# A change to a kernel

A Trainium2 kernel in Tile for eight cores. Each change is traced through the code before it is run; then its result is given, and at the end why.

## The inputs

From the reference program:

~~~python
D_MODEL = 1024
BATCH = 1
SEQ = 2048
DEPTH = 1
MIX_WIDTH = D_MODEL
GLA_WIDTH = MIX_WIDTH // 2
GLA_HEADS = 4
GLA_DV = GLA_WIDTH // GLA_HEADS
GLA_DK = GLA_DV // 2
GLA_KEY_WIDTH = GLA_HEADS * GLA_DK
GATE_RANK = 16
GATE_TAU = 16.0
CHUNK = 64
FNET_WIDTH = MIX_WIDTH - GLA_WIDTH
FNET_GROUPS = 4
FNET_GDIM = FNET_WIDTH // FNET_GROUPS
LN_EPS = 1e-5
RMS_EPS = 1e-6
DEEPNORM_ALPHA = (2.0 * DEPTH) ** 0.25
DEEPNORM_BETA = (8.0 * DEPTH) ** -0.25
_SPLITS = [GLA_KEY_WIDTH,
           GLA_KEY_WIDTH,
           GLA_WIDTH,
           GATE_RANK,
           GATE_RANK,
           GLA_WIDTH,
           FNET_WIDTH,
           FNET_WIDTH]
IN_WIDTH = sum(_SPLITS)
_OFFSETS = list(np.cumsum(_SPLITS)[:-1])
kernel_name = "hybrid_gla_fnet_deepnorm_encoder"
_drawn_inputs = setup_float32
def setup_float32(seed: int = 0) -> dict:
    key = jax.random.key(0)
    ks = jax.random.split(key, 12)
    x = jax.random.normal(ks[0], (BATCH, SEQ, D_MODEL), jnp.float32)
    w_in = jax.random.normal(ks[1], (DEPTH, D_MODEL, IN_WIDTH), jnp.float32) * D_MODEL ** -0.5
    v0, v1 = 2 * GLA_KEY_WIDTH, 2 * GLA_KEY_WIDTH + GLA_WIDTH
    w_in = w_in.at[:, :, v0:v1].multiply(DEEPNORM_BETA)
    w_gate_up_fwd = jax.random.normal(ks[2], (DEPTH, GATE_RANK, GLA_KEY_WIDTH), jnp.float32) * GATE_RANK ** -0.5
    b_gate_fwd = jax.random.normal(ks[3], (DEPTH, GLA_KEY_WIDTH), jnp.float32) * 0.1
    w_gate_up_bwd = jax.random.normal(ks[4], (DEPTH, GATE_RANK, GLA_KEY_WIDTH), jnp.float32) * GATE_RANK ** -0.5
    b_gate_bwd = jax.random.normal(ks[5], (DEPTH, GLA_KEY_WIDTH), jnp.float32) * 0.1
    gla_norm_g = 1.0 + 0.02 * jax.random.normal(ks[6], (DEPTH, GLA_WIDTH), jnp.float32)
    w_fnet = jax.random.normal(ks[7], (DEPTH, FNET_GROUPS, FNET_GDIM, FNET_GDIM), jnp.float32) * FNET_GDIM ** -0.5
    w_out = jax.random.normal(ks[8], (DEPTH, MIX_WIDTH, D_MODEL), jnp.float32) * (MIX_WIDTH ** -0.5 * DEEPNORM_BETA)
    ln_g = 1.0 + 0.02 * jax.random.normal(ks[9], (DEPTH, D_MODEL), jnp.float32)
    ln_b = 0.02 * jax.random.normal(ks[10], (DEPTH, D_MODEL), jnp.float32)
    return {"x": x, "w_in": w_in, "w_gate_up_fwd": w_gate_up_fwd, "b_gate_fwd": b_gate_fwd,
            "w_gate_up_bwd": w_gate_up_bwd, "b_gate_bwd": b_gate_bwd, "gla_norm_g": gla_norm_g,
            "w_fnet": w_fnet, "w_out": w_out, "ln_g": ln_g, "ln_b": ln_b}
def setup_float32(seed=0):
    import zlib
    import numpy as np
    out = dict(_drawn_inputs(seed))
    spreads = {}
    factors = {'w_gate_up_fwd': 4.062,
     'b_gate_fwd': 8.0,
     'w_gate_up_bwd': 3.977,
     'b_gate_bwd': 8.0,
     'gla_norm_g': 8.0,
     'ln_g': 2.85,
     'ln_b': 2.921}
    for name, (base, spread) in spreads.items():
        noise = np.random.default_rng([zlib.crc32(name.encode()), seed]).standard_normal(out[name].shape)
        drawn = base * np.exp(spread * noise) if base else spread * noise
        out[name] = __import__('jax').numpy.asarray(drawn.astype(out[name].dtype))
    for name, factor in factors.items():
        out[name] = (out[name] * factor).astype(out[name].dtype)
    return out
def setup_inputs():
    return {k: jnp.asarray(v).astype(jnp.bfloat16) for k, v in setup_float32(0).items()}
~~~

## The kernel

This version passes the check below. Lines that stand in the diff are not repeated here, as marked.

~~~python
import numpy as np
# ... lines 2 to 7 stand in the diff
ALU = mybir.AluOpType
NPBF = ml_dtypes.bfloat16
# ... lines 10 to 29 stand in the diff
        "SC": np.sin(2 * np.pi * s * t / 128),
        "O1": np.full((128, 128), 1.0 / 128),
    }
    off, o = {}, 0
    for k, v in parts.items():
        off[k] = o
        o += v.shape[1]
    return np.concatenate(list(parts.values()), 1).astype(NPBF), off
def _core_tables():
# ... lines 39 to 53 stand in the diff
    x, w_in, w_out = ins["x"], ins["w_in"], ins["w_out"]
    out = outs[0]
    cst_np, co = _shared_consts()
    ctab_np = _core_tables()
    cst_d = nc.inline_tensor(cst_np, name="cst_tab")
    ctab_d = nc.inline_tensor(ctab_np, name="core_tab")
    pid = nc.sync.partition_id()
    NCST = cst_np.shape[1]
    NTAB = ctab_np.shape[2]
    with tc.sbuf_pool(name="sb", bufs=1) as sb, tc.psum_pool(name="pp", bufs=8) as pp:
        def ps(shape, dtype=F32):
# ... lines 65 to 93 stand in the diff
        nc.gpsimd.dma_start(out=w2[32:33, 0:256], in_=ins["b_gate_fwd"][0:1, :])
# ... lines 95 to 108 stand in the diff
        eps_l = T([128, 1], F32, name="eps_l")
# ... lines 110 to 153 stand in the diff
            p = ps([128, 512])
            mm(p[:], lhsT=gT[:, t * 128:(t + 1) * 128], rhs=w2[:], start=True, stop=True)
            y = sb.tile([128, 512], F32, name="gy", tag="f512", bufs=4)
            nc.vector.tensor_scalar(y[:], p[:], -40.0, None, op0=ALU.max)
            nc.scalar.activation(y[:], y[:], AF.Exp, scale=-1.0)
            nc.scalar.activation(y[:], y[:], AF.Ln, bias=1.0)
# ... lines 160 to 340 stand in the diff
            mm(pm[:].rearrange("p a i -> p (a i)"), lhsT=C("O1"), rhs=o2[:], start=True, stop=True)
            rr = sb.tile([128, 2, 256], F32, name="rr", tag="f512", bufs=4)
            nc.scalar.activation(rr[:], pm[:], AF.Ln, bias=eps_r[:])
            nc.scalar.activation(rr[:], rr[:], AF.Exp, scale=-0.5)
# ... lines 345 to 397 stand in the diff
~~~

## The check

Each version is built for the chip and then run in the instruction-level simulator with its race detector on. The run must end, and the outputs must be finite and agree with the reference within bounds. A version can fail by a data race, a semaphore race, a deadlock, NaN or inf, wrong values, a read of memory that it has not written, or a refusal by the build. The simulator fills memory that was never written with NaN and refuses most reads of bytes that still belong to an earlier tile. Tile gives a tile its slot at its first write; tiles of one tag take their slots in the order in which the code first writes them, while other ready work may be reordered; a deadlock over slots is found when the kernel is built. The race detector takes semaphore waits and drains, with what follows from them, as order. Queue order serves between TensorE's matmuls and transposes, except in the row-tile case below; on another engine it does not order a compute instruction's write after an earlier compute instruction's read, whatever the distance. It also counts as data races, when nothing orders them, two engines on one PSUM bank and 32-partition quadrant, reads included; two matmuls from different row tiles of one tiling mode into one bank and quadrant; and two Pool instructions in which different Q7 cores both read or both write the same 16 partitions, the cores being counted from each operand's start partition. A wait on an engine's compute instruction covers its earlier compute instructions. Most reads of SBUF or PSUM bytes last written under another tensor's name are refused, padding included.

## Change 1, to the kernel above

~~~diff
--- before.py
+++ after.py
@@ -2,6 +2,7 @@
 import ml_dtypes
 import concourse.bass as bass
 from concourse import mybir
+from concourse.replica_groups import get_cc_xor_peer_info
 BF = mybir.dt.bfloat16
 F32 = mybir.dt.float32
 AF = mybir.ActivationFunctionType
@@ -10,20 +11,20 @@
 S, D = 2048, 1024
 GROUPS = [list(range(8))]
 ALPHA = 2.0 ** 0.25
+KN = 129
 def input_shard_spec():
     return {}
 def _shared_consts():
     r = np.arange(128)
     i_ = np.eye(128)
-    j_ = i_[::-1]
     s, t = r[:, None], r[None, :]
     f = -1.0 / 16.0
     parts = {
-        "A": np.concatenate([i_, i_], 1),
-        "B": np.concatenate([j_, -j_], 1),
+        "I": i_,
+        "J": i_[::-1],
+        "ON": np.full((128, 128), f),
         "TF": np.concatenate([(s <= t) * 1.0 - (s <= 63), (s <= t) * 1.0, (s > t) * 1.0], 1) * f,
         "TB": np.concatenate([(s >= t) * 1.0 - (s >= 64), (s >= t) * 1.0, (s < t) * 1.0], 1) * f,
-        "ON": np.full((128, 128), f),
         "MF": (s < t) * 1.0 + 2.0 * (s == t),
         "MB": (s > t) * 1.0,
         "CC": np.cos(2 * np.pi * s * t / 128),
@@ -39,15 +40,14 @@
     n = np.arange(1024) + 0.5
     tabs = []
     for c in range(8):
-        k = np.arange(256) + 256 * c
+        k = np.arange(KN) + 128 * c
         th = 2 * np.pi * n[:, None] * k[None, :] / S
-        cs = np.cos(th).reshape(8, 128, 256).transpose(1, 0, 2).reshape(128, 2048)
-        sn = np.sin(th).reshape(8, 128, 256).transpose(1, 0, 2).reshape(128, 2048)
-        al = 0.5 * np.cos(np.pi * k / S)[None].repeat(128, 0)
-        be = 0.5 * np.sin(np.pi * k / S)[None].repeat(128, 0)
-        cp = np.arange(8)
-        cm = np.stack([cp < c, cp < c, cp > c, cp > c], 1).reshape(1, 32).repeat(128, 0)
-        tabs.append(np.concatenate([al, be, cm, cs, sn], 1))
+        cs = np.cos(th).reshape(8, 128, KN).transpose(1, 0, 2)
+        sn = np.sin(th).reshape(8, 128, KN).transpose(1, 0, 2)
+        ko = np.concatenate([k[0:128], k[128:0:-1]])
+        al = np.cos(np.pi * ko / S)[None].repeat(128, 0)
+        be = np.sin(np.pi * ko / S)[None].repeat(128, 0)
+        tabs.append(np.concatenate([cs.reshape(128, -1), sn.reshape(128, -1), al, be], 1))
     return np.stack(tabs).astype(NPBF)
 def kernel(tc, ins, outs):
     nc = tc.nc
@@ -65,29 +65,26 @@
             return pp.tile(shape, dtype, tag="ps", name="ps")
         def T(shape, dtype=BF, name=None):
             return sb.tile(shape, dtype, name=name)
+        nc.scalar.preload_act_table_set("natural_log_exp_and_others")
         cst = T([128, NCST], name="cst")
-        xa = T([128, D], name="xa")
-        xb = T([128, D], name="xb")
-        xo = T([128, 2, D], name="xo")
+        xab = T([128, 2, D], name="xab")
+        wvg = T([128, 8, 544], name="wvg")
         wbig = sb.tile([128, 4, 8, 512], BF, name="wbig", tag="big")
-        wu, wqk, wv, wzf = (wbig[:, i] for i in range(4))
-        wgz = T([128, 8, 544], name="wgz")
+        wqk, wu, wzg, wzf = (wbig[:, i] for i in range(4))
         wo = T([128, 8, D], name="wo")
         w2 = T([33, 512], name="w2")
         wf = T([128, 512], name="wf")
-        tab = T([128, 544], name="tab")
-        dft = T([128, 4096], name="dft")
+        tab = T([128, NTAB], name="tab")
         lng = T([128, D], name="lng")
         lnb = T([128, D], name="lnb")
         gg = T([128, 4], name="gg")
-        def win(c0, c1):
-            return w_in[0, :, c0:c1].rearrange("(a p) c -> p a c", p=128)
-        nc.sync.dma_start(out=xa[:], in_=x[0, bass.ds(pid * 128, 128), :])
-        nc.sync.dma_start(out=xb[:], in_=x[0, bass.ds(pid * (-128) + 1920, 128), :])
+        def win(c0, c1, a0=0, a1=8):
+            return w_in[0, a0 * 128:a1 * 128, c0:c1].rearrange("(a p) c -> p a c", p=128)
         nc.scalar.dma_start(out=cst[:], in_=cst_d[:, :])
-        nc.sync.dma_start(out=wu, in_=win(1568, 2080))
-        nc.sync.dma_start(out=xo[:], in_=x[0, bass.ds(pid * 256, 256), :].rearrange("(t p) d -> p t d", p=128))
-        nc.scalar.dma_start(out=wgz[:], in_=win(1024, 1568))
+        nc.sync.dma_start(out=xab[:, 0, :], in_=x[0, bass.ds(pid * 128, 128), :])
+        nc.sync.dma_start(out=xab[:, 1, :], in_=x[0, bass.ds(pid * (-128) + 1920, 128), :])
+        nc.sync.dma_start(out=wvg[:, 0:4], in_=win(512, 1056, 0, 4))
+        nc.sync.dma_start(out=wvg[:, 4:8], in_=win(512, 1056, 4, 8))
         nc.gpsimd.memset(w2[:], 0.0)
         nc.gpsimd.dma_start(out=w2[0:16, 0:256], in_=ins["w_gate_up_fwd"][0, :, :])
         nc.gpsimd.dma_start(out=w2[16:32, 256:512], in_=ins["w_gate_up_bwd"][0, :, :])
@@ -95,14 +92,14 @@
         nc.gpsimd.dma_start(out=w2[32:33, 256:512], in_=ins["b_gate_bwd"][0:1, :])
         nc.gpsimd.dma_start(out=gg[:], in_=ins["gla_norm_g"][0, :].rearrange("(h p) -> p h", p=128))
         nc.sync.dma_start(out=wqk, in_=win(0, 512))
-        nc.scalar.dma_start(out=wv, in_=win(512, 1024))
-        nc.gpsimd.dma_start(out=wf[:].rearrange("p (g d) -> p g d", g=4), in_=ins["w_fnet"][0].rearrange("g c d -> c g d"))
-        nc.sync.dma_start(out=tab[:], in_=ctab_d[bass.ds(pid, 1), :, 0:544].rearrange("o p f -> p (o f)"))
-        nc.sync.dma_start(out=dft[:], in_=ctab_d[bass.ds(pid, 1), :, 544:NTAB].rearrange("o p f -> p (o f)"))
-        nc.scalar.dma_start(out=wzf, in_=win(2080, 2592))
+        nc.sync.dma_start(out=wu, in_=win(1568, 2080))
+        nc.sync.dma_start(out=wzg, in_=win(1056, 1568))
+        nc.sync.dma_start(out=wzf, in_=win(2080, 2592))
+        nc.sync.dma_start(out=wf[:].rearrange("p (g d) -> p g d", g=4), in_=ins["w_fnet"][0].rearrange("g c d -> c g d"))
+        nc.sync.dma_start(out=tab[:], in_=ctab_d[bass.ds(pid, 1), :, :].rearrange("o p f -> p (o f)"))
         nc.sync.dma_start(out=wo[:], in_=w_out[0].rearrange("(a p) d -> p a d", p=128))
-        nc.gpsimd.dma_start(out=lng[:], in_=ins["ln_g"][0, :].partition_broadcast(128))
-        nc.gpsimd.dma_start(out=lnb[:], in_=ins["ln_b"][0, :].partition_broadcast(128))
+        nc.sync.dma_start(out=lng[:], in_=ins["ln_g"][0, :].partition_broadcast(128))
+        nc.sync.dma_start(out=lnb[:], in_=ins["ln_b"][0, :].partition_broadcast(128))
         def C(name, lo=0, n=128):
             return cst[:, co[name] + lo: co[name] + lo + n]
         eps_r = T([128, 1], F32, name="eps_r")
@@ -110,44 +107,22 @@
         nc.vector.memset(eps_r[:], 1e-6)
         nc.vector.memset(eps_l[:], 1e-5)
         mm = nc.tensor.matmul
-        xeo = T([128, 8, 256], name="xeo")
-        for i in range(4):
-            p = ps([128, 2, 256])
-            for j in range(2):
-                d = 2 * i + j
-                mm(p[:, j, :], lhsT=xa[:, d * 128:(d + 1) * 128], rhs=C("A", 0, 256), start=True, stop=False)
-                mm(p[:, j, :], lhsT=xb[:, d * 128:(d + 1) * 128], rhs=C("B", 0, 256), start=False, stop=True)
-            if i % 2 == 0:
-                nc.vector.tensor_copy(xeo[:, 2 * i:2 * i + 2, :], p[:])
-            else:
-                nc.scalar.copy(xeo[:, 2 * i:2 * i + 2, :], p[:])
-        umine = T([128, 1024], name="umine")
-        for e in range(2):
-            p = ps([128, 512])
-            for d in range(8):
-                mm(p[:], lhsT=xeo[:, d, e * 128:(e + 1) * 128], rhs=wu[:, d, :], start=d == 0, stop=d == 7)
-            if e == 0:
-                nc.vector.tensor_copy(umine[:, 0:512], p[:])
-            else:
-                nc.scalar.copy(umine[:, 512:1024], p[:])
-        uall = T([128, 8, 1024], name="uall")
-        with tc.collective(replica_groups=GROUPS, shared_outs=[uall[:]], sems=1) as cc:
-            inc = cc.remote_dma_broadcast_einops(uall[:], umine[:], remote_sem=cc.sems[0], repeat="R p f -> S p R f")
-            cc.wait_inc(cc.sems[0], inc, acquire=[uall[:]])
         xT = T([128, 8, 256], name="xT")
         for t in range(2):
             p = ps([128, 8, 128], BF)
             for d in range(8):
-                nc.tensor.transpose(p[:, d, :], xo[:, t, d * 128:(d + 1) * 128], C("A"))
+                nc.tensor.transpose(p[:, d, :], xab[:, t, d * 128:(d + 1) * 128], C("I"))
             if t == 0:
                 nc.vector.tensor_copy(xT[:, :, 0:128], p[:])
             else:
                 nc.scalar.copy(xT[:, :, 128:256], p[:])
+        xTr = T([128, 8, 128], name="xTr")
+        nc.gpsimd.tensor_copy(xTr[:], xT[:, :, 255:127:-1])
         gT = T([33, 256], name="gT")
         nc.gpsimd.memset(gT[32:33, :], 1.0)
         p = ps([32, 256])
         for d in range(8):
-            mm(p[:], lhsT=wgz[:, d, 0:32], rhs=xT[:, d, :], start=d == 0, stop=d == 7)
+            mm(p[:], lhsT=wvg[:, d, 512:544], rhs=xT[:, d, :], start=d == 0, stop=d == 7)
         nc.vector.tensor_copy(gT[0:32, :], p[:])
         L = []
         for t in range(2):
@@ -160,181 +135,186 @@
             l = T([128, 512], name=f"L{t}")
             nc.vector.scalar_tensor_tensor(l[:], p[:], -1.0, y[:], op0=ALU.mult, op1=ALU.max)
             L.append(l)
-        qT = T([128, 2, 2, 128], name="qT")
-        kT = T([128, 2, 2, 128], name="kT")
+        v = []
+        for t in range(2):
+            p = ps([128, 512])
+            for d in range(8):
+                mm(p[:], lhsT=xT[:, d, t * 128:(t + 1) * 128], rhs=wvg[:, d, 0:512], start=d == 0, stop=d == 7)
+            vt = T([128, 512], name=f"v{t}")
+            nc.scalar.copy(vt[:], p[:])
+            v.append(vt)
         def projT(w, c0):
             p = ps([128, 2, 256])
             for j in range(2):
                 for d in range(8):
                     mm(p[:, j, :], lhsT=w[:, d, c0 + j * 128:c0 + (j + 1) * 128], rhs=xT[:, d, :], start=d == 0, stop=d == 7)
             return p
+        qT = T([128, 2, 2, 128], name="qT")
+        kT = T([128, 2, 2, 128], name="kT")
         p = projT(wqk, 256)
         nc.vector.tensor_copy(kT[:].rearrange("p a t i -> p a (t i)"), p[:])
-        p = projT(wqk, 0)
-        nc.vector.tensor_scalar(qT[:].rearrange("p a t i -> p a (t i)"), p[:], 0.125, None, op0=ALU.mult)
-        v = []
-        for t in range(2):
-            p = ps([128, 512])
-            for d in range(8):
-                mm(p[:], lhsT=xT[:, d, t * 128:(t + 1) * 128], rhs=wv[:, d, :], start=d == 0, stop=d == 7)
-            vt = T([128, 512], name=f"v{t}")
-            nc.scalar.copy(vt[:], p[:])
-            v.append(vt)
         pk = ps([128, 2, 2, 128], BF)
         for t in range(2):
             for a in range(2):
-                nc.tensor.transpose(pk[:, t, a, :], kT[:, a, t, :], C("A"))
-        kd = []
-        for t in range(2):
-            p = ps([128, 512])
-            mm(p[:, 0:256], lhsT=C("TF", 256), rhs=L[t][:, 0:256], start=True, stop=t == 1)
-            if t == 0:
-                mm(p[:, 0:256], lhsT=C("ON"), rhs=L[1][:, 0:256], start=False, stop=True)
-            mm(p[:, 256:512], lhsT=C("TB", 256), rhs=L[t][:, 256:512], start=True, stop=t == 0)
-            if t == 1:
-                mm(p[:, 256:512], lhsT=C("ON"), rhs=L[0][:, 256:512], start=False, stop=True)
-            en = sb.tile([128, 2, 256], BF, name="en", tag="en", bufs=2)
-            nc.scalar.activation(en[:].rearrange("p a b -> p (a b)"), p[:], AF.Exp)
-            kt = T([128, 2, 256], name=f"kd{t}")
-            for a in range(2):
-                nc.vector.tensor_tensor(kt[:, a, :], pk[:, t].rearrange("p a i -> p (a i)"), en[:, a, :], op=ALU.mult)
-            kd.append(kt)
-        kvmine = T([128, 520], name="kvmine")
-        pt = ps([128, 4])
+                nc.tensor.transpose(pk[:, t, a, :], kT[:, a, t, :], C("I"))
+        send = T([128, 8, 2, 66], name="send")
+        pt = ps([128, 4, 2])
         for dr in range(2):
             for a in range(2):
                 for t in range(2):
-                    mm(pt[:, dr * 2 + a:dr * 2 + a + 1], lhsT=L[t][:, dr * 256 + a * 128:dr * 256 + (a + 1) * 128],
-                       rhs=C("ON", 0, 1), start=t == 0, stop=t == 1)
-        nc.vector.tensor_copy(kvmine[:, 512:516], pt[:])
-        nc.vector.tensor_tensor(kvmine[:, 516:520], pt[:], kvmine[:, 512:516], op=ALU.subtract)
-        p = ps([128, 4, 128])
+                    s = t if dr == 0 else 1 - t
+                    mm(pt[:, dr * 2 + a, s:s + 1], lhsT=L[t][:, dr * 256 + a * 128:dr * 256 + (a + 1) * 128],
+                       rhs=C("ON", 0, 1), start=True, stop=True)
+        dec = T([128, 4, 2], F32, name="dec")
+        nc.scalar.activation(dec[:], pt[:], AF.Exp)
+        s5 = send[:].rearrange("p (e h) s f -> p e h s f", h=2)
+        for vh in range(2):
+            nc.vector.tensor_copy(s5[:, :, vh, :, 64], dec[:])
+            nc.vector.tensor_tensor(s5[:, :, vh, :, 65], dec[:], s5[:, :, vh, :, 64], op=ALU.subtract)
+        for t in range(2):
+            p = ps([128, 512])
+            mm(p[:, 0:256], lhsT=C("TF", 256), rhs=L[t][:, 0:256], start=True, stop=True)
+            mm(p[:, 256:512], lhsT=C("TB", 256), rhs=L[t][:, 256:512], start=True, stop=True)
+            en = sb.tile([128, 2, 256], BF, name="en", tag="en", bufs=2)
+            nc.scalar.activation(en[:].rearrange("p a b -> p (a b)"), p[:], AF.Exp)
+            kd = sb.tile([128, 2, 256], BF, name="kd", tag="kd", bufs=2)
+            nc.vector.tensor_tensor(kd[:], pk[:, t].rearrange("p a i -> p (a i)").unsqueeze(1).broadcast_to([128, 2, 256]), en[:], op=ALU.mult)
+            p = ps([128, 2, 4, 64])
+            for dr in range(2):
+                for h in range(4):
+                    r0 = 64 * (h % 2)
+                    mm(p[r0:r0 + 64, dr, 2 * (h // 2):2 * (h // 2) + 2, :].rearrange("p a f -> p (a f)"), lhsT=kd[:, dr, h * 64:(h + 1) * 64],
+                       rhs=v[t][:, h * 128:(h + 1) * 128], start=True, stop=True)
+            nc.vector.tensor_copy(send[:, 0:4, t, 0:64], p[:, 0])
+            nc.scalar.copy(send[:, 4:8, 1 - t, 0:64], p[:, 1])
+        recv = T([128, 8, 2, 66], name="recv")
+        with tc.collective(replica_groups=GROUPS, shared_outs=[recv[:]], sems=1) as cc:
+            inc = cc.remote_dma_broadcast_einops(recv[:].rearrange("p r s f -> p r (s f)"), send[:].rearrange("p r s f -> p r (s f)"),
+                                                 remote_sem=cc.sems[0], rearrange="R P S F -> S P R F")
+            cc.wait_inc(cc.sems[0], inc, acquire=[recv[:]])
+        pA = ps([128, 512])
+        for d in range(8):
+            mm(pA[:], lhsT=xT[:, d, 0:128], rhs=wu[:, d, :], start=d == 0, stop=d == 7)
+        ua = T([128, 512], F32, name="ua")
+        nc.scalar.copy(ua[:], pA[:])
+        pB = ps([128, 512])
+        for d in range(8):
+            mm(pB[:], lhsT=xTr[:, d, :], rhs=wu[:, d, :], start=d == 0, stop=d == 7)
+        umine = T([128, 1024], name="umine")
+        nc.vector.tensor_tensor(umine[:, 0:512], ua[:], pB[:], op=ALU.add)
+        nc.vector.tensor_tensor(umine[:, 512:1024], ua[:], pB[:], op=ALU.subtract)
+        uall = T([128, 8, 1024], name="uall")
+        with tc.collective(replica_groups=GROUPS, shared_outs=[uall[:]], sems=1) as cc:
+            inc = cc.remote_dma_broadcast_einops(uall[:], umine[:], remote_sem=cc.sems[0], repeat="R p f -> S p R f")
+            cc.wait_inc(cc.sems[0], inc, acquire=[uall[:]])
+        dsum = T([128, 8, 2], F32, name="dsum")
+        nc.vector.tensor_tensor(dsum[:], recv[:, :, :, 64], recv[:, :, :, 65], op=ALU.add)
+        st = T([128, 16, 64], F32, name="st")
+        back = T([128, 8, 2, 64], name="back")
+        nc.vector.memset(st[:, 0, :], 0.0)
+        order = [(r, 0) for r in range(8)] + [(r, 1) for r in range(7, -1, -1)]
+        for i in range(15):
+            r, s = order[i]
+            nc.vector.scalar_tensor_tensor(st[:, i + 1, :], st[:, i, :], dsum[:, r, s:s + 1], recv[:, r, s, 0:64], op0=ALU.mult, op1=ALU.add)
+            if i == 6:
+                nc.scalar.copy(back[:, :, 0, :], st[:, 0:8, :])
+        nc.scalar.copy(back[:, :, 1, :], st[:, 15:7:-1, :])
+        Sin = T([128, 8, 2, 64], name="Sin")
+        with tc.collective(replica_groups=GROUPS, shared_outs=[Sin[:]], sems=1) as cc:
+            inc = cc.remote_dma_broadcast_einops(Sin[:].rearrange("p r s f -> p r (s f)"), back[:].rearrange("p r s f -> p r (s f)"),
+                                                 remote_sem=cc.sems[0], rearrange="R P S F -> S P R F")
+            cc.wait_inc(cc.sems[0], inc, acquire=[Sin[:]])
+        p = projT(wqk, 0)
+        nc.vector.tensor_scalar(qT[:].rearrange("p a t i -> p a (t i)"), p[:], 0.125, None, op0=ALU.mult)
+        Adiag, qS = [[None, None], [None, None]], []
         for dr in range(2):
-            for h in range(4):
-                r0 = 64 * (h % 2)
-                for t in range(2):
-                    mm(p[r0:r0 + 64, dr * 2 + h // 2, :], lhsT=kd[t][:, dr, h * 64:(h + 1) * 64],
-                       rhs=v[t][:, h * 128:(h + 1) * 128], start=t == 0, stop=t == 1)
-        nc.vector.tensor_copy(kvmine[:, 0:512], p[:].rearrange("p a b -> p (a b)"))
-        kvall = T([128, 8, 520], name="kvall")
-        with tc.collective(replica_groups=GROUPS, shared_outs=[kvall[:]], sems=1) as cc:
-            inc = cc.remote_dma_broadcast_einops(kvall[:], kvmine[:], remote_sem=cc.sems[0], repeat="R p f -> S p R f")
-            cc.wait_inc(cc.sems[0], inc, acquire=[kvall[:]])
-        Adiag, Aoff, qS, kws, qos = [[None, None], [None, None]], [None, None], [], [], []
-        for dr in range(2):
-            ex = T([128, 2, 2, 3, 128], name=f"ex{dr}")
+            ex = T([128, 2, 2, 2, 128], name=f"ex{dr}")
             nx = T([128, 2, 2, 128], name=f"nx{dr}")
             for t in range(2):
+                p = ps([128, 2, 256])
                 for a in range(2):
-                    p = ps([128, 384])
-                    mm(p[:], lhsT=L[t][:, dr * 256 + a * 128:dr * 256 + (a + 1) * 128],
-                       rhs=C("TB" if dr else "TF", 0, 384), start=True, stop=True)
-                    nc.scalar.activation(ex[:, a, t].rearrange("p k i -> p (k i)"), p[:], AF.Exp)
-                    nc.scalar.activation(nx[:, a, t, :], p[:, 0:128], AF.Exp, scale=-1.0)
+                    mm(p[:, a, :], lhsT=L[t][:, dr * 256 + a * 128:dr * 256 + (a + 1) * 128],
+                       rhs=C("TB" if dr else "TF", 0, 256), start=True, stop=True)
+                nc.scalar.activation(ex[:, t].rearrange("p a k i -> p a (k i)"), p[:], AF.Exp)
+                nc.scalar.activation(nx[:, t], p[:, :, 0:128], AF.Exp, scale=-1.0)
             qm = T([128, 2, 2, 128], name=f"qm{dr}")
             km = T([128, 2, 2, 128], name=f"km{dr}")
             qs = T([128, 2, 2, 128], name=f"qs{dr}")
-            qo = T([128, 2, 128], name=f"qo{dr}")
-            kw = T([128, 2, 128], name=f"kw{dr}")
-            tq, tk = (1, 0) if dr == 0 else (0, 1)
-            nc.vector.tensor_tensor(qm[:], qT[:], ex[:, :, :, 0, :], op=ALU.mult)
-            nc.vector.tensor_tensor(km[:], kT[:], nx[:], op=ALU.mult)
-            nc.vector.tensor_tensor(qs[:, :, tk, :], qT[:, :, tk, :], ex[:, :, tk, 1, :], op=ALU.mult)
-            nc.vector.tensor_tensor(qo[:], qT[:, :, tq, :], ex[:, :, tq, 1, :], op=ALU.mult)
-            nc.vector.tensor_tensor(kw[:], kT[:, :, tk, :], ex[:, :, tk, 2, :], op=ALU.mult)
-            edge = 127 if dr == 0 else 0
-            for a in range(2):
-                nc.vector.tensor_scalar(qs[:, a, tq, :], qo[:, a, :], ex[:, a, tk, 1, edge:edge + 1], None, op0=ALU.mult)
+            for t in range(2):
+                nc.vector.tensor_tensor(qm[:, t], qT[:, :, t, :], ex[:, t, :, 0, :], op=ALU.mult)
+                nc.vector.tensor_tensor(km[:, t], kT[:, :, t, :], nx[:, t], op=ALU.mult)
+                nc.vector.tensor_tensor(qs[:, t], qT[:, :, t, :], ex[:, t, :, 1, :], op=ALU.mult)
             qS.append(qs)
-            kws.append(kw)
-            qos.append(qo)
             m = C("MB" if dr else "MF").unsqueeze(1).broadcast_to([128, 4, 128])
             for j in range(2):
                 r = slice(64 * j, 64 * j + 64)
                 p = ps([128, 2, 2, 128])
                 for t in range(2):
                     for a in range(2):
-                        mm(p[:, t, a, :], lhsT=km[r, a, t, :], rhs=qm[r, a, t, :], start=True, stop=True)
+                        mm(p[:, t, a, :], lhsT=km[r, t, a, :], rhs=qm[r, t, a, :], start=True, stop=True)
                 A = T([128, 2, 2, 128], name=f"A{dr}{j}")
                 nc.vector.tensor_tensor(A[:].rearrange("p t a i -> p (t a) i"), p[:].rearrange("p t a i -> p (t a) i"), m, op=ALU.mult)
                 Adiag[dr][j] = A
-        for j in range(2):
-            r = slice(64 * j, 64 * j + 64)
-            p = ps([128, 2, 2, 128])
-            for dr in range(2):
-                for a in range(2):
-                    mm(p[:, dr, a, :], lhsT=kws[dr][r, a, :], rhs=qos[dr][r, a, :], start=True, stop=True)
-            A = T([128, 2, 2, 128], name=f"Ao{j}")
-            nc.scalar.copy(A[:], p[:])
-            Aoff[j] = A
-        def silu2(p, dst):
-            th = sb.tile([128, 2, 256], F32, name="th", tag="f512", bufs=4)
-            nc.scalar.activation(th[:], p[:], AF.Tanh, scale=0.5)
-            nc.vector.scalar_tensor_tensor(dst, th[:], 1.0, p[:], op0=ALU.add, op1=ALU.mult)
-        gh = T([128, 4], F32, name="gh")
-        nc.vector.tensor_scalar(gh[:], gg[:], 0.5, None, op0=ALU.mult)
+        nc.scalar.preload_act_table_set("silu_and_others")
         szg = T([128, 4, 256], name="szg")
         for i in range(2):
-            p = projT(wgz, 32 + i * 256)
-            silu2(p, szg[:, 2 * i:2 * i + 2, :])
-            for j in range(2):
-                h = 2 * i + j
-                nc.vector.tensor_scalar(szg[:, h, :], szg[:, h, :], gh[:, h:h + 1], None, op0=ALU.mult)
+            p = projT(wzg, i * 256)
+            nc.scalar.activation(szg[:, 2 * i:2 * i + 2, :], p[:], AF.Silu)
+        nc.vector.tensor_tensor(szg[:], szg[:], gg[:].unsqueeze(2).broadcast_to([128, 4, 256]), op=ALU.mult)
         szf = T([128, 4, 2, 256], name="szf")
-        ab = tab[:, 0:512].rearrange("p (a k) -> p a k", a=2)
+        ab = tab[:, 16 * KN:16 * KN + 512].rearrange("p (a k) -> p a k", a=2)
         for i in range(2):
             p = projT(wzf, i * 256)
             s = sb.tile([128, 2, 256], BF, name="sf", tag="sf", bufs=2)
-            silu2(p, s[:])
+            nc.scalar.activation(s[:], p[:], AF.Silu)
             for j in range(2):
                 nc.vector.tensor_tensor(szf[:, 2 * i + j], s[:, j, :].unsqueeze(1).broadcast_to([128, 2, 256]), ab, op=ALU.mult)
-        cm = tab[:, 512:544].rearrange("p (c a) -> p c a", a=4)
-        tf = [T([128, 16, 2], F32, name=f"tf{i}") for i in range(3)]
-        tb = [T([128, 16, 2], F32, name=f"tb{i}") for i in range(3)]
-        for i in range(3):
-            nc.gpsimd.memset(tf[i][:], 0.0)
-            nc.gpsimd.memset(tb[i][:], 0.0)
-        tot = T([128, 8, 4], F32, name="tot")
-        nc.vector.tensor_tensor(tot[:], kvall[:, :, 512:516], kvall[:, :, 516:520], op=ALU.add)
-        nc.vector.tensor_tensor(tf[0][:, 0:8, :], tot[:, :, 0:2], cm[:, :, 0:2], op=ALU.mult)
-        nc.vector.tensor_tensor(tb[0][:, 8:16, :], tot[:, :, 2:4], cm[:, :, 2:4], op=ALU.mult)
-        gx = T([128, 8, 4], F32, name="gx")
-        nc.vector.tensor_tensor(tf[1][:, 0:8, :], tf[0][:, 1:9, :], tf[0][:, 2:10, :], op=ALU.add)
-        nc.vector.tensor_tensor(tf[2][:, 0:8, :], tf[1][:, 0:8, :], tf[1][:, 2:10, :], op=ALU.add)
-        nc.vector.tensor_tensor(gx[:, :, 0:2], tf[2][:, 0:8, :], tf[2][:, 4:12, :], op=ALU.add)
-        nc.vector.tensor_tensor(tb[1][:, 8:16, :], tb[0][:, 7:15, :], tb[0][:, 6:14, :], op=ALU.add)
-        nc.vector.tensor_tensor(tb[2][:, 8:16, :], tb[1][:, 8:16, :], tb[1][:, 6:14, :], op=ALU.add)
-        nc.vector.tensor_tensor(gx[:, :, 2:4], tb[2][:, 8:16, :], tb[2][:, 4:12, :], op=ALU.add)
-        gw = T([128, 8, 4], F32, name="gw")
-        nc.scalar.activation(gw[:], gx[:], AF.Exp)
-        nc.vector.tensor_tensor(gw[:], gw[:], cm, op=ALU.mult)
-        acc = T([128, 4, 128], F32, name="acc")
-        Sin = T([128, 4, 128], name="Sin")
-        for i in range(7):
-            for dp in range(4):
-                c = i if dp < 2 else i + 1
-                src = kvall[:, c, dp * 128:(dp + 1) * 128]
-                dst = Sin if i == 6 else acc
-                if i == 0:
-                    nc.vector.tensor_scalar(dst[:, dp, :], src, gw[:, c, dp:dp + 1], None, op0=ALU.mult)
-                else:
-                    nc.vector.scalar_tensor_tensor(dst[:, dp, :], src, gw[:, c, dp:dp + 1], acc[:, dp, :], op0=ALU.mult, op1=ALU.add)
         mix = T([128, 8, 256], name="mix")
+        m1 = T([128, 512], name="m1")
+        m2 = T([128, 512], name="m2")
+        nm2 = T([128, 512], name="nm2")
+        p = ps([128, 512])
+        mm(p[:], lhsT=C("CC"), rhs=wf[:], start=True, stop=True)
+        nc.scalar.activation(m1[:], p[:], AF.Copy, scale=1.0 / 512)
+        p = ps([128, 512])
+        mm(p[:], lhsT=C("SC"), rhs=wf[:], start=True, stop=True)
+        nc.scalar.activation(m2[:], p[:], AF.Copy, scale=1.0 / 512)
+        nc.scalar.activation(nm2[:], p[:], AF.Copy, scale=-1.0 / 512)
+        dv = tab[:, 0:16 * KN].rearrange("p (e a k) -> p e a k", e=2, a=8)
+        for g in range(4):
+            p = ps([128, 2, KN])
+            for e in range(2):
+                for a in range(8):
+                    mm(p[:, e, :], lhsT=uall[:, a, e * 512 + g * 128:e * 512 + (g + 1) * 128], rhs=dv[:, e, a, :], start=a == 0, stop=a == 7)
+            rt = sb.tile([128, 2, KN], BF, name="rt", tag="rt", bufs=2)
+            nc.scalar.copy(rt[:], p[:])
+            gs = slice(g * 128, (g + 1) * 128)
+            p2 = ps([128, 2, 2, 128])
+            fw, bw = slice(0, 128), slice(128, 0, -1)
+            first = True
+            for q, s, sl, mo in ((0, 0, fw, nm2), (0, 1, bw, m2), (1, 0, fw, m2), (1, 1, bw, nm2)):
+                mm(p2[:, q, s, :], lhsT=m1[:, gs], rhs=rt[:, q, sl], start=True, stop=False)
+                mm(p2[:, q, s, :], lhsT=mo[:, gs], rhs=rt[:, 1 - q, sl], start=False, stop=True)
+            yt = sb.tile([128, 2, 256], BF, name="yt", tag="yt", bufs=2)
+            nc.vector.tensor_tensor(yt[:], p2[:].rearrange("p q s i -> p q (s i)"), szf[:, g], op=ALU.mult)
+            nc.vector.tensor_tensor(mix[:, 4 + g, :], yt[:, 0, :], yt[:, 1, :], op=ALU.add)
+        nc.scalar.preload_act_table_set("natural_log_exp_and_others")
         for j in range(2):
             po = ps([128, 2, 256])
             r = slice(64 * j, 64 * j + 64)
+            first = True
             for a in range(2):
                 h = 2 * a + j
-                vh = [v[t][:, h * 128:(h + 1) * 128] for t in range(2)]
-                mm(po[:, a, 0:128], lhsT=vh[0], rhs=Adiag[0][j][:, 0, a, :], start=a == 0, stop=False)
-                mm(po[:, a, 0:128], lhsT=vh[0], rhs=Adiag[1][j][:, 0, a, :], start=False, stop=False)
-                mm(po[:, a, 128:256], lhsT=vh[0], rhs=Aoff[j][:, 0, a, :], start=False, stop=False)
-                mm(po[:, a, 128:256], lhsT=vh[1], rhs=Adiag[0][j][:, 1, a, :], start=False, stop=False)
-                mm(po[:, a, 128:256], lhsT=vh[1], rhs=Adiag[1][j][:, 1, a, :], start=False, stop=False)
-                mm(po[:, a, 0:128], lhsT=vh[1], rhs=Aoff[j][:, 1, a, :], start=False, stop=False)
+                for t in range(2):
+                    for dr in range(2):
+                        mm(po[:, a, t * 128:(t + 1) * 128], lhsT=v[t][:, h * 128:(h + 1) * 128], rhs=Adiag[dr][j][:, t, a, :], start=first, stop=False)
+                        first = False
             for a in range(2):
-                for dr in range(2):
-                    mm(po[:, a, :], lhsT=Sin[r, dr * 2 + a, :], rhs=qS[dr][r, a].rearrange("p t i -> p (t i)"), start=False, stop=a == 1 and dr == 1)
+                for t in range(2):
+                    for dr in range(2):
+                        s = t if dr == 0 else 1 - t
+                        mm(po[:, a, t * 128:(t + 1) * 128], lhsT=Sin[r, dr * 4 + a * 2:dr * 4 + a * 2 + 2, s, :],
+                           rhs=qS[dr][r, t, a, :], start=False, stop=a == 1 and t == 1 and dr == 1)
             o2 = sb.tile([128, 512], BF, name="o2", tag="o2", bufs=2)
             nc.scalar.activation(o2[:], po[:].rearrange("p a i -> p (a i)"), AF.Square)
             pm = ps([128, 2, 256])
@@ -345,53 +325,35 @@
             rz = sb.tile([128, 2, 256], F32, name="rz", tag="f512", bufs=4)
             nc.vector.tensor_tensor(rz[:], rr[:], szg[:, j:4:2, :], op=ALU.mult)
             nc.vector.tensor_tensor(mix[:, j:4:2, :], po[:], rz[:], op=ALU.mult)
-        m1 = T([128, 512], name="m1")
-        m2 = T([128, 512], name="m2")
-        nm2 = T([128, 512], name="nm2")
-        p = ps([128, 512])
-        mm(p[:], lhsT=C("CC"), rhs=wf[:], start=True, stop=True)
-        nc.scalar.activation(m1[:], p[:], AF.Copy, scale=1.0 / 512)
-        p = ps([128, 512])
-        mm(p[:], lhsT=C("SC"), rhs=wf[:], start=True, stop=True)
-        nc.scalar.activation(m2[:], p[:], AF.Copy, scale=1.0 / 512)
-        nc.scalar.activation(nm2[:], p[:], AF.Copy, scale=-1.0 / 512)
-        dv = dft[:].rearrange("p (e a k) -> p e a k", e=2, a=8)
-        for g in range(4):
-            p = ps([128, 2, 256])
-            for e in range(2):
-                for a in range(8):
-                    mm(p[:, e, :], lhsT=uall[:, a, e * 512 + g * 128:e * 512 + (g + 1) * 128], rhs=dv[:, e, a, :], start=a == 0, stop=a == 7)
-            rt = sb.tile([128, 2, 256], BF, name="rt", tag="rt", bufs=2)
-            nc.scalar.copy(rt[:], p[:])
-            gs = slice(g * 128, (g + 1) * 128)
-            p2 = ps([128, 2, 256])
-            mm(p2[:].rearrange("p a k -> p (a k)"), lhsT=m1[:, gs], rhs=rt[:].rearrange("p a k -> p (a k)"), start=True, stop=False)
-            mm(p2[:, 0, :], lhsT=nm2[:, gs], rhs=rt[:, 1, :], start=False, stop=False)
-            mm(p2[:, 1, :], lhsT=m2[:, gs], rhs=rt[:, 0, :], start=False, stop=True)
-            yt = sb.tile([128, 2, 256], BF, name="yt", tag="yt", bufs=2)
-            nc.vector.tensor_tensor(yt[:], p2[:], szf[:, g], op=ALU.mult)
-            nc.vector.tensor_tensor(mix[:, 4 + g, :], yt[:, 0, :], yt[:, 1, :], op=ALU.add)
         res = T([128, 2, D], name="res")
-        for t in range(2):
-            h = sb.tile([128, D], F32, name="h", tag="h", bufs=2)
-            st = sb.tile([128, 2, 6], F32, name="st", tag="st", bufs=2)
-            for n in range(2):
-                p = ps([128, 512])
-                for e in range(8):
-                    mm(p[:], lhsT=mix[:, e, t * 128:(t + 1) * 128], rhs=wo[:, e, n * 512:(n + 1) * 512], start=e == 0, stop=e == 7)
-                nc.vector.scalar_tensor_tensor(h[:, n * 512:(n + 1) * 512], xo[:, t, n * 512:(n + 1) * 512], ALPHA, p[:], op0=ALU.mult, op1=ALU.add)
-                nc.vector.bn_stats(st[:, n, :], h[:, n * 512:(n + 1) * 512])
-            mv = sb.tile([128, 2], F32, name="mv", tag="mv", bufs=2)
-            nc.vector.bn_aggr(mv[:], st[:].rearrange("p a b -> p (a b)"))
-            rs = sb.tile([128, 1], F32, name="rs", tag="rs", bufs=2)
-            nc.scalar.activation(rs[:], mv[:, 1:2], AF.Ln, bias=eps_l[:])
-            nc.scalar.activation(rs[:], rs[:], AF.Exp, scale=-0.5)
-            hn = sb.tile([128, D], BF, name="hn", tag="hn", bufs=2)
-            nc.vector.tensor_scalar(hn[:], h[:], mv[:, 0:1], rs[:], op0=ALU.subtract, op1=ALU.mult)
-            nc.vector.tensor_tensor(hn[:], hn[:], lng[:], op=ALU.mult)
-            nc.vector.tensor_tensor(res[:, t, :], hn[:], lnb[:], op=ALU.add)
-        rall = sb.tile([128, 8, 2, D], BF, name="rall", tag="big")
-        with tc.collective(replica_groups=GROUPS, shared_outs=[rall[:]], sems=1) as cc:
-            inc = cc.remote_dma_broadcast_einops(rall[:], res[:], remote_sem=cc.sems[0], repeat="R p t f -> S p R t f")
-            cc.wait_inc(cc.sems[0], inc, acquire=[rall[:]])
-        nc.sync.dma_start(out=out[0].rearrange("(r t p) d -> p r t d", p=128, t=2), in_=rall[:])
+        rall = sb.tile([128, 2, 8, D], BF, name="rall", tag="big")
+        with tc.collective(replica_groups=GROUPS, shared_outs=[rall[:]], sems=2) as cc:
+            for t in range(2):
+                h = sb.tile([128, D], F32, name="h", tag="h", bufs=2)
+                stt = sb.tile([128, 2, 6], F32, name="stt", tag="stt", bufs=2)
+                for n in range(2):
+                    p = ps([128, 512])
+                    for i, e in enumerate((4, 5, 6, 7, 0, 2, 1, 3)):
+                        mm(p[:], lhsT=mix[:, e, t * 128:(t + 1) * 128], rhs=wo[:, e, n * 512:(n + 1) * 512], start=i == 0, stop=i == 7)
+                    hs = slice(n * 512, (n + 1) * 512)
+                    nc.vector.scalar_tensor_tensor(h[:, hs], xab[:, t, hs], ALPHA, p[:], op0=ALU.mult, op1=ALU.add)
+                    nc.vector.bn_stats(stt[:, n, :], h[:, hs])
+                mv = sb.tile([128, 2], F32, name="mv", tag="mv", bufs=2)
+                nc.vector.bn_aggr(mv[:], stt[:].rearrange("p a b -> p (a b)"))
+                rs = sb.tile([128, 1], F32, name="rs", tag="rs", bufs=2)
+                nc.scalar.activation(rs[:], mv[:, 1:2], AF.Ln, bias=eps_l[:])
+                nc.scalar.activation(rs[:], rs[:], AF.Exp, scale=-0.5)
+                hn = sb.tile([128, D], BF, name="hn", tag="hn", bufs=2)
+                nc.vector.tensor_scalar(hn[:], h[:], mv[:, 0:1], rs[:], op0=ALU.subtract, op1=ALU.mult)
+                nc.vector.tensor_tensor(hn[:], hn[:], lng[:], op=ALU.mult)
+                nc.vector.tensor_tensor(res[:, t, :], hn[:], lnb[:], op=ALU.add)
+                total = sum(bin(get_cc_xor_peer_info(r, r).peer_dma_mask).count("1") for r in range(8))
+                for arm in tc.SwitchCoreId([mybir.EngineType.Pool], n=128):
+                    r = arm.logical % 8
+                    peer = get_cc_xor_peer_info(arm.logical, r)
+                    slot = r if t == 0 else 7 - r
+                    cc.remote_dma(rall[:, t, slot, :], res[:, t, :], remote_sem=cc.sems[t], pid=peer.peer_pid,
+                                  routing_id=peer.peer_routing_id, dma_engine_mask=peer.peer_dma_mask)
+                    if r == 0:
+                        cc.wait_inc(cc.sems[t], total, acquire=[rall[:, t]])
+                nc.sync.dma_start(out=out[0, t * 1024:(t + 1) * 1024, :].rearrange("(r p) d -> p r d", p=128), in_=rall[:, t])
~~~

### Trace

**1. Hunks, in order.**
- Import of `get_cc_xor_peer_info`; `KN = 129`; constants `I`, `J` replace `A`, `B`.
- `_core_tables`: 129 frequencies per core; `al`, `be` lose the factor 0.5; the width becomes `NTAB` = 2·8·129 + 512 = 2576.
- Loads: `xab` replaces `xa`, `xb`, `xo`; `wvg` is new; `wbig` holds `wqk, wu, wzg, wzf`.
- Even/odd fold: `xTr` on Pool, then `ua`, `pB`, `umine`.
- State exchange: all-to-all of `send` to `recv`, a scan in `st`, all-to-all of `back` to `Sin`.
- `ex`, `nx`, `qm`, `km`, `qs` are laid out with t first; `Aoff` goes; Silu replaces Tanh.
- FNet: `rt` of 129 columns, read forwards and backwards.
- Output: `rall` (tag "big"), two semaphores, `SwitchCoreId`, per-core `cc.remote_dma`, and one store of `out` per t.

**2. Tokens and fold.** Core c holds block c in `xab[:, 0]` and block 15-c in `xab[:, 1]`. Column i of `xT[:, :, 255:127:-1]` is token 1920-128c+127-i = 2047-(128c+i), the mirror of token 128c+i. So `umine` holds the sum in 0:512 and the difference in 512:1024, as `A` and `B` gave before. The Pool copy is SBUF to SBUF, which is legal for that engine.

**3. Tables.** `dv` is `tab[:, 0:2064]`, and `ab` is `tab[:, 2064:2576]`; the width is 2576. For i = 0 of the second block the token is 2048-(128c+128), so k = 128c+128; i = 127 gives k = 128c+1. `k[128:0:-1]` and `bw = slice(128, 0, -1)` both run 128 to 1, so they match. At 2048-k the cosine sum and `al` change sign, while the sine sum and `be` do not. Term 0 becomes al·(m1·C + m2·S), term 1 be·(m1·S - m2·C). The tuple list has `m2` at (0,1) and `nm2` at (1,1): correct. The lost 0.5 matches Silu against the former doubled `silu2`; `gh` goes for the same reason.

**4. PSUM flags.** Do the four starts in `p2` destroy one another? Each start is followed by its only accumulation before the next start, and a cleared bit leaves finished data in place. In `po`, only the first matmul has `start=first`; the others find bits clear and overwrite, or set and add. One `po` uses one 64-row tile for its `Sin` terms, j fixed. `p` of `[128, 2, KN]` takes 258 fp32, inside one bank. Within a j the `A` products also stay in one row tile.

**5. State exchange.** Slot e = dr·4 + a·2 + vh. `send[:, 0:4, t]` and `send[:, 4:8, 1 - t]` fill all eight slots over t = 0, 1; columns 64 and 65 are filled through `s5`. The `dec` slot `s = t if dr == 0 else 1 - t` agrees. "R P S F -> S P R F" puts slot S of core R at slot R of core S.

First scan trip: (0,0), `st[1] = st[0]*dsum[0,0] + recv[0,0]`. Trip 7: (7,0) writes `st[8]`. Trip 14: (1,1) writes `st[15]`. `back[:, r, 0]` is `st[r]`; `st[:, 15:7:-1]` gives r = 0 state 15 and r = 7 state 8. For dr = 1, s = 0 is block 15-r, so the same order runs backwards through the sequence. The `Sin` slices use e and s the same way, and head h = 2a+j sits in rows 64j. This closes.

**6. Operands and space.** `kd` takes one PSUM input (`pk`) and one SBUF input; `umine` takes `ua` and `pB`; the final `mix` takes `po` and `rz`. The limit of one PSUM tensor input is kept. A rough sum of the SBUF tiles is near 185 KiB per partition, clear of the 208 KiB that the Trainium skill gives as usable.

**7. Final exchange: who sends to whom?** In each arm, `r = arm.logical % 8` and `peer = get_cc_xor_peer_info(arm.logical, r)`. By the function's name the peer is the core number XOR r. Core 0: r = 0, peer 0. Core 3: r = 3, peer 3^3 = 0. Core 7: r = 7, peer 0. Each arm holds one `cc.remote_dma`, with no loop over peers. So all eight sends go to core 0, and none goes to cores 1 to 7. `total`, summed over (r, r) for r in 0..7, counts the same eight senders, and `if r == 0: cc.wait_inc(...)` places the wait on core 0 alone. This is a gather to one core where the old code broadcast to all.

On core 0 the slots are r for t = 0 and 7-r for t = 1, which agrees with blocks r and 15-r. Each t has its own semaphore, so neither wait can be met by the other half's increments.

**8. Who reads `rall`?** `nc.sync.dma_start(out=out[0, t * 1024:(t + 1) * 1024, :]..., in_=rall[:, t])` has the indentation of `for arm`, so it is outside the switch and runs on every core. On core 3 no instruction and no peer has written `rall[:, 0]`.

What lies there? `rall` shares tag "big" with `wbig`, at one buffer: 4·8·512·2 = 32 KiB against 2·8·1024·2 = 32 KiB, the same bytes. They were last written by the weight loads under the name `wbig`.

**9. Does a line close it?** `shared_outs=[rall[:]]` declares the tile but moves no data. The `acquire=[rall[:, t]]` is inside `if r == 0`. The store has no core condition. If only core 0's output were compared, values there would be right, yet the read on cores 1 to 7 still takes bytes last written under another tensor's name, which the check refuses. How strictly that rule treats a tile declared in `shared_outs` is not visible in the printed lines.

**10. Remaining places.** The last `wbig` readers are the `wzf` projections, before `rall` in code, so the slot can turn over without a cycle. `h` and `stt` have two buffers for two trips. The behaviour of `preload_act_table_set` is not shown.

**11. Weighing.** The arithmetic, layouts and PSUM groups hold. The fault is the store of `rall` on the seven cores that receive nothing: it occurs on every schedule, at t = 0 first. The forecast is a refused read of another tile's bytes; the main doubt is whether cores other than 0 are held to that rule.

Verdict before the run: it reads memory that it has not written, or goes out of bounds (chance of passing: 33 in 100).

### Result

The version was refused by the build.

~~~text
AssertionError: matmul: the stationary operand (lhsT) lowers to [[1024, 64], [128, 2], [1, 64]], which must be a [K, M] pattern with exactly one free dimension (got 3 dims including the partition dim); slice or rearrange lhsT so its free dims merge (the compiler back end: "RHS AP can only have one free dimension")
~~~

## Trying a fix

The message says that a stationary operand keeps two free dims: 64 partitions at pitch 1024, then step 128 count 2, then step 1 count 64. That is `lhsT=Sin[r, dr * 4 + a * 2:dr * 4 + a * 2 + 2, s, :]` in the `po` loop. The changed `Sin` is `[128, 8, 2, 64]`: a row holds 1024 elements, one step of the slot dim is 2*64 = 128, and fixing `s` leaves a gap of 64 between the two 64-wide halves of a head. They cannot merge into 128 columns. The old `Sin[r, dr * 2 + a, :]` was dense. A repair can put the halves side by side for each `s`. A local copy does so without touching the exchange's pattern. The other printed `lhsT` slices have one free dim.

~~~diff
--- before.py
+++ after.py
@@ -300,4 +300,7 @@
             nc.vector.tensor_tensor(mix[:, 4 + g, :], yt[:, 0, :], yt[:, 1, :], op=ALU.add)
         nc.scalar.preload_act_table_set("natural_log_exp_and_others")
+        Sp = T([128, 2, 8, 64], name="Sp")
+        for s in range(2):
+            nc.vector.tensor_copy(Sp[:, s], Sin[:, :, s, :])
         for j in range(2):
             po = ps([128, 2, 256])
@@ -314,5 +317,5 @@
                     for dr in range(2):
                         s = t if dr == 0 else 1 - t
-                        mm(po[:, a, t * 128:(t + 1) * 128], lhsT=Sin[r, dr * 4 + a * 2:dr * 4 + a * 2 + 2, s, :],
+                        mm(po[:, a, t * 128:(t + 1) * 128], lhsT=Sp[r, s, dr * 4 + a * 2:dr * 4 + a * 2 + 2, :].rearrange("p a f -> p (a f)"),
                            rhs=qS[dr][r, t, a, :], start=False, stop=a == 1 and t == 1 and dr == 1)
             o2 = sb.tile([128, 512], BF, name="o2", tag="o2", bufs=2)
~~~

In `Sp` the slot step is 64 elements, so two slots merge into 128 contiguous columns in the order vh, f, which is the head's column order. The copy reads `Sin` after its acquire and adds 2 KiB per partition to about 185 KiB. The values stay the same. The larger risk is the final exchange, hidden until now: cores 1 to 7 store `rall` without having received anything, which may be refused. Chance of passing: 42 in 100.

The patched version read memory that it had not written, or went out of bounds.

~~~text
concourse.bass_interp.WorkerFailure: Worker process crashed during simulation: 2 (exit code 1), 3 (exit code 1), 5 (exit code 1), 6 (exit code 1), 7 (exit code 1), 8 (exit code 1)
Worker 2 raised RuntimeError: Attempt to read data for sbuf tensor rall_713 (id: 82) accessed memory that's potentially conflicting with
- wbig_106 (line 72, id: 9)
(The other workers' errors are in this exception's `raised`, and on stderr.)
~~~

### A second try, on top of the first

The run shows the first fault gone: the build now passes. The refusal was hidden behind it, and trace steps 7 to 9 had found it. `rall_713` is read where `wbig_106` was written last, the two sharing tag "big". Each arm sends once, to `get_cc_xor_peer_info(arm.logical, r)`, by name core r^r = 0. The `rall` store follows the join on every core, so seven cores read bytes that nobody sent. The join pads their count but brings no data. The message lists workers 2, 3, 5, 6, 7 and 8; the rest is not shown. A repair can deliver each half wherever it is stored. A core-0 store would leave `out` unwritten elsewhere, so each half is broadcast on its own semaphore. The broadcast places by sender, so store r takes block r or 15-r.

~~~diff
--- before.py
+++ after.py
@@ -351,12 +351,7 @@
                 nc.vector.tensor_tensor(hn[:], hn[:], lng[:], op=ALU.mult)
                 nc.vector.tensor_tensor(res[:, t, :], hn[:], lnb[:], op=ALU.add)
-                total = sum(bin(get_cc_xor_peer_info(r, r).peer_dma_mask).count("1") for r in range(8))
-                for arm in tc.SwitchCoreId([mybir.EngineType.Pool], n=128):
-                    r = arm.logical % 8
-                    peer = get_cc_xor_peer_info(arm.logical, r)
-                    slot = r if t == 0 else 7 - r
-                    cc.remote_dma(rall[:, t, slot, :], res[:, t, :], remote_sem=cc.sems[t], pid=peer.peer_pid,
-                                  routing_id=peer.peer_routing_id, dma_engine_mask=peer.peer_dma_mask)
-                    if r == 0:
-                        cc.wait_inc(cc.sems[t], total, acquire=[rall[:, t]])
-                nc.sync.dma_start(out=out[0, t * 1024:(t + 1) * 1024, :].rearrange("(r p) d -> p r d", p=128), in_=rall[:, t])
+                inc = cc.remote_dma_broadcast_einops(rall[:, t], res[:, t, :], remote_sem=cc.sems[t], repeat="R p f -> S p R f")
+                cc.wait_inc(cc.sems[t], inc, acquire=[rall[:, t]])
+                for r in range(8):
+                    b = r if t == 0 else 15 - r
+                    nc.sync.dma_start(out=out[0, b * 128:(b + 1) * 128, :], in_=rall[:, t, r, :])
~~~

Every core now receives both halves before its stores, and `inc` comes from the call that sends. The stores cover blocks 0 to 7 and 15 down to 8, once each, and no SBUF is added. New are two broadcasts in one collective and a destination that is a slice of the declared tile; the calls printed elsewhere use one broadcast on a whole tile. Wrong values or a race further back could still show. Chance of passing: 73 in 100.

The patched version passed the check.

The run confirms that both faults are gone for the check; nothing was run on a chip. Before its t = 0 stores a core has received the half that they store, not necessarily both halves: they wait for the count on their own half. The patch cures them: `Sp` gives the matmul a dense operand, and every core receives what it stores. It gives up the send to one core and brings back the broadcast to all, but keeps the two halves, each with its semaphore. No run tested the broadcast without `Sp`, nor a store on core 0 alone. The import of `get_cc_xor_peer_info` is now unused.

## Why change 1 failed

Two rules decide. By the build's message, a stationary operand must be a `[K, M]` pattern with exactly one free dimension. Before the change `Sin` was `[128, 4, 128]` and `Sin[r, dr * 2 + a, :]` was one contiguous run.

The second fault showed once the build passed. By the check's rules, most reads of bytes last written under another tensor's name are refused, and the run refused this one. `shared_outs` declares the tile, and the padded wait count orders the read after the join, but neither moves data into `rall`. That all eight sends go to core 0 is read from the name of `get_cc_xor_peer_info`, whose body is not printed; the refused read fits it. The old broadcast protected the store: every core received all of `rall` before it stored it.

On a chip. The build refuses this version, so no program exists and nothing reaches a chip.

The trace in hindsight. Step 5 closed `Sin` with "The `Sin` slices use e and s the same way", which checks the values read but not the strides. Step 6, on operands, counted PSUM inputs only and never looked at a `lhsT`. Writing out the steps from `T([128, 8, 2, 64], name="Sin")` would have shown two free dims. Step 11's "The arithmetic, layouts and PSUM groups hold" was false of that layout.

Steps 8 and 9 were right about the store of `rall`: the run of the first try refused that read. In the version as changed the build stopped first, so the verdict named a real fault but not the one that came first.

Step 7 misread `cc.wait_inc`, which it placed "on core 0 alone". The call executes nothing and only declares a count, and a store after the join waits for the largest count over the arms. The other cores were therefore made to wait too; what they lacked was data.

To carry over. When a tile gains an axis and a matmul's `lhsT` slices around it, write out the step and count of each free dim and check that they merge into one. When a send goes to one core, check that every core that reads the destination has received or written those bytes itself: a wait brings no data.
